# A change to a kernel

A Trainium2 kernel in raw Bass. Each change is traced through the code before it is run; then its result is given, and at the end why.

## The inputs

From the reference program:

~~~python
D_MODEL = 2048
BATCH = 1
SEQ = 256
DEPTH = 1
EPS = 1e-6
NEG_INF = -1e30
FORCE = 1e9
ROPE_THETA = 500000.0
Q_BLOCK = 128
MLA_HEADS = 16
MLA_NOPE = 128
MLA_ROPE = 64
MLA_QK = MLA_NOPE + MLA_ROPE
MLA_V = 128
MLA_Q_RANK = 512
MLA_KV_RANK = 512
NSA_HEADS = 16
NSA_GROUPS = 4
NSA_HPG = NSA_HEADS // NSA_GROUPS
NSA_DK = 192
NSA_DV = 128
NSA_ROPE = NSA_DK // 4
CMP_LEN = 32
CMP_STRIDE = 16
CMP_HIDDEN_K = 4 * NSA_DK
CMP_HIDDEN_V = 4 * NSA_DV
SLC_LEN = 64
SLC_TOPK = 16
WINDOW = 512
SLC_Q_CHUNK = 32
N_BRANCHES = 2
D_FF = -(-8 * D_MODEL // (3 * 256)) * 256
IN_SIZES = (
    MLA_Q_RANK, MLA_KV_RANK, MLA_ROPE,
    NSA_HEADS * NSA_DK,
    NSA_GROUPS * NSA_DK, NSA_GROUPS * NSA_DV,
    NSA_GROUPS * NSA_DK, NSA_GROUPS * NSA_DV,
    NSA_GROUPS * NSA_DK, NSA_GROUPS * NSA_DV,
    NSA_HEADS * 3,
    N_BRANCHES * D_MODEL,
)
D_IN = sum(IN_SIZES)
kernel_name = "hybrid_mla_nsa_gated_swiglu"
~~~

The reference program's inputs, by name, type and shape:

~~~text
x: float32 [1, 256, 2048]
attn_norm_g: float32 [1, 2048]
w_in: float32 [1, 2048, 12144]
mla_q_lat_g: float32 [1, 512]
mla_kv_lat_g: float32 [1, 512]
mla_w_uq: float32 [1, 512, 3072]
mla_w_uk: float32 [1, 512, 2048]
mla_w_uv: float32 [1, 512, 2048]
mla_q_norm_g: float32 [1, 192]
mla_k_norm_g: float32 [1, 192]
nsa_q_norm_g: float32 [1, 192]
nsa_k_norm_g: float32 [1, 3, 192]
cmp_pe_k: float32 [1, 32, 192]
cmp_pe_v: float32 [1, 32, 128]
cmp_k_w1: float32 [1, 6144, 768]
cmp_k_b1: float32 [1, 768]
cmp_k_w2: float32 [1, 768, 192]
cmp_k_b2: float32 [1, 192]
cmp_v_w1: float32 [1, 4096, 512]
cmp_v_b1: float32 [1, 512]
cmp_v_w2: float32 [1, 512, 128]
cmp_v_b2: float32 [1, 128]
w_proj_mla: float32 [1, 2048, 2048]
w_proj_nsa: float32 [1, 2048, 2048]
w_out: float32 [1, 2048, 2048]
ffn_norm_g: float32 [1, 2048]
w_ffn_gate: float32 [1, 2048, 5632]
w_ffn_up: float32 [1, 2048, 5632]
w_ffn_down: float32 [1, 5632, 2048]
~~~

## The kernel

This version passes the check below. Parts that the changes do not touch are left out, as marked.

~~~python
from contextlib import ExitStack, nullcontext
import concourse.bass as bass
from concourse import mybir
F32 = mybir.dt.float32
F32R = mybir.dt.float32r
BF16 = mybir.dt.bfloat16
ALU = mybir.AluOpType
ACT = mybir.ActivationFunctionType
AXX = mybir.AxisListType.X
P = 128
D = 2048
SEQ = 256
TT = SEQ // P
KD = D // P
EPS = 1e-6
HEADS, GROUPS = 16, 4
HPG = HEADS // GROUPS
DK, DV = 192, 128
RANK = 512
MLA_NOPE, MLA_ROT, NSA_ROT = 128, 64, 48
CMP_LEN, CMP_STRIDE = 32, 16
NCMP = (SEQ - CMP_LEN) // CMP_STRIDE + 1
CROWS = GROUPS * NCMP
HID_K, HID_V = 4 * DK, 4 * DV
HALF = DK // 2
D_FF = -(-8 * D // (3 * 256)) * 256
KF = D_FF // P
N = 512
NT = D // N
FT = D_FF // N
# ... lines 31 to 34 left out
O_Q = O_KR + MLA_ROT
O_KC = O_Q + HEADS * DK
# ... lines 37 to 47 left out
NCONST, NFIRST = 22, 5
class Step:
    def __init__(self, kind, kinds=(), bank=None, which=None, tile=None, pair=None, slot=None, job=None, lo=None, hi=None,
                 weight=None, col=None, lhs=None, chunk=None, m=None, width=None, rows=None, step=0, start=0,
                 first=False, last=False, off=None, w=None, c0=None, c1=None, h=None):
        self.kind, self.kinds, self.bank, self.which, self.tile, self.pair = kind, kinds, bank, which, tile, pair
        self.slot, self.job, self.lo, self.hi, self.h = slot, job, lo, hi, h
        self.weight, self.col, self.lhs, self.chunk, self.m, self.width, self.rows = weight, col, lhs, chunk, m, width, rows
        self.step, self.start, self.first, self.last = step, start, first, last
        self.off, self.w, self.c0, self.c1 = off, w, c0, c1
        self.base, self.per, self.ahead = {}, {}, None
class Phase:
    def __init__(self, steps, times=1):
        self.steps, self.times = steps, times
# ... lines 62 to 80 left out
def count(s, i, kind, more=0):
    n, per = s.base.get(kind, 0) + more, s.per.get(kind, 0)
    return i * per + n if per else n
def wait(eng, sem, value):
    if isinstance(value, int) and value <= 0:
        return
    eng.wait_ge(sem, value)
def tile_units(out, weight, col, lhs, chunks, width, per_unit, rows=P, k0=0, **about):
    steps = []
    for c in range(0, chunks, per_unit):
        m = min(per_unit, chunks - c)
        steps.append(Step("unit", ("unit",), bank=out, weight=weight, col=col, lhs=lhs, chunk=k0 + c, m=m,
                          width=width, rows=rows, first=c == 0, last=c + m == chunks, **about))
    return steps
def weave(units, extras):
    steps = []
    for k, u in enumerate(units):
        steps.append(u)
        steps += extras.get(k, [])
    for k in sorted(extras):
        if k >= len(units):
            steps += extras[k]
    return steps
def done(bank, what, **about):
    return Step("done_" + what, ("tile" + bank,), bank=bank, **about)
# ... lines 106 to 111 left out
def turn_heads(which, a, b, before=0):
# ... lines 113 to 128 left out
    return extras
def merge_extras(*many):
    out = {}
    for e in many:
        for k, v in e.items():
# ... lines 134 to 171 stand in the diff
    u += tile_units("B", "mla_w_uv", 0, "ckv", 4, N, 2, step=N)
    u += tile_units("A", "w_in", O_GM, "x", KD, N, 2, step=N)
    ex = {1: [done("A", "mla_k"), k_sq("mla")],
          2: [k_scale("mla")],
          3: [done("B", "mla_q", h=0), q_sq("mla", 0)],
# ... lines 177 to 181 left out
    u = tile_units("A", "ks_kw", 0, "x", KD, 2 * DK, 2, step=DK)
    u += tile_units("B", "vs_vw", 0, "x", KD, 2 * DV, 4, step=DV)
    u += tile_units("A", "w_in", O_Q, "x", KD, 2 * DK, 2, step=4 * DK)
    u += tile_units("B", "w_in", O_Q + 2 * DK, "x", KD, 2 * DK, 2, step=4 * DK)
    u += tile_units("A", "w_proj_mla", 0, "om", KD, N, 2, step=N)
    ex = {7: [done("A", "nsa_k"), k_sq("nsa")],
# ... lines 188 to 196 left out
    def merged(back):
        u = tile_units("A", "w_in", O_GM + D, "x", KD, N, 2, step=N, start=0 if not back else N)
        u += tile_units("B", "w_proj_nsa", 0, "on", KD, N, 2, step=N, start=0 if not back else N)
        ex = {7: [done("A", "gate_n")], 15: [Step("done_y_n", ("tileB", "merged"), bank="B", tile=back)]}
# ... lines 201 to 207 left out
    for n in range(NT):
        bank = "AB"[n % 2]
        what, t = ("turn_h", n - 1) if n else ("turn_merged", NT - 1)
        ex = {k + 1: [Step(what, ("fill", "sfill"), pair=k, tile=t)] for k in range(2)}
        g += weave(tile_units(bank, "w_out", n * N, "m", KD, N, 2), ex) + [done(bank, "h", tile=n)]
    phases.append(Phase(g))
    def ffn(back):
        u = tile_units("A", "w_ffn_gate", 0, "x", KD, N, 2, step=N, start=N if back else 0)
        u += tile_units("B", "w_ffn_up", 0, "x", KD, N, 2, step=N, start=N if back else 0)
        ex = {7: [Step("done_ff_gate", ("tileA", "ff"), bank="A")], 15: [done("B", "ff_up")]}
# ... lines 218 to 228 left out
        bank = "AB"[n % 2]
        u = tile_units(bank, "w_ffn_down", n * N, "ff", KF, N, 2)
        ex = {2: [Step("turn_ff", ("fill", "sfill"), pair=0, tile=FT - 1)], 3: [Step("turn_ff", ("fill", "sfill"), pair=1, tile=FT - 1)]} if n == 0 else {}
# ... lines 232 to 234 left out
def build(nc, A, out):
    PH = schedule()
    with ExitStack() as ctx:
        def sem(name):
            return ctx.enter_context(nc.semaphore(name))
# ... lines 240 to 247 left out
        def sb(name, shape, dt=F32):
# ... lines 249 to 257 left out
        rot = sb("rot", [P, 4, 128])
        ident = sb("ident", [P, P])
        identb = sb("identb", [P, P], BF16)
        maskb = sb("maskb", [P, P], BF16)
        cmaskb = sb("cmaskb", [P, TT, GROUPS, CROWS], BF16)
        cos_n = sb("cos_n", [P, TT, NSA_ROT // 2])
        sin_n = sb("sin_n", [P, TT, NSA_ROT // 2])
        cos_c = sb("cos_c", [CROWS, NSA_ROT // 2])
        sin_c = sb("sin_c", [CROWS, NSA_ROT // 2])
        g_head = sb("g_head", [P, 6, DK])
# ... lines 268 to 281 left out
        x_sb = over("x_sb", [P, TT, D], F32, 16)
        rows_sb = over("rows_sb", [2 * KD, P], F32, 32)
        pe_k_sb = over("pe_k_sb", [CMP_LEN, DK], F32, 32.5)
        pe_v_sb = over("pe_v_sb", [CMP_LEN, DV], F32, 33.25)
        fk = [over(f"fk_{p}", [HALF, 2 * CMP_LEN, CROWS], F32R, 16 + 15 * k) for k, p in enumerate(("hi", "lo"))]
        fv = [over(f"fv_{p}", [P, CMP_LEN, CROWS], F32R, 46 + 7.5 * k) for k, p in enumerate(("hi", "lo"))]
        lat = over("lat", [P, TT, 2, RANK], F32, 61)
        kv = over("kv", [P, TT, 1280], F32, 69)
        kc_turned = over("kc_turned", [HALF, GROUPS, 2, SEQ], F32, 79)
        vc_turned = over("vc_turned", [P, GROUPS, SEQ], F32, 87)
        flat = over("flat", [P, CMP_LEN, CROWS], F32, 91)
        g_lat = over("g_lat", [P, 2, RANK], F32, 98.5)
        cos_m = over("cos_m", [P, TT, MLA_ROT // 2], F32, 102.5)
        sin_m = over("sin_m", [P, TT, MLA_ROT // 2], F32, 102.75)
        peT_k = over("peT_k", [HALF, 2, CMP_LEN], F32, 103)
        peT_v = over("peT_v", [P, CMP_LEN], F32, 103.25)
        hid = over("hid", [CROWS, HID_K + HID_V], F32, 69)
        hid_a = over("hid_a", [CROWS, HID_K + HID_V], F32, 74)
        b1 = over("b1", [CROWS, HID_K + HID_V], F32, 79)
        hT = [over(f"hT_{p}", [P, 10, CROWS], F32R, 84 + 2.5 * k) for k, p in enumerate(("hi", "lo"))]
        kc = over("kc", [CROWS, DK], F32, 89)
# ... lines 303 to 320 left out
        S, TP, OP, QT = ps[4], ps[5], ps[6], ps[7]
        rx, hrx, msx = small[:, 0:2], small[:, 2:4], small[:, 4:6]
        ms, rs = small[:, 8:24], small[:, 24:40]
        mhalf = small[:, 40:56]
        mx, nm, sm, rc = small[:, 56:59], small[:, 59:62], small[:, 62:65], small[:, 65:68]
        hss, rh, rh2 = small[:, 72:80], small[:, 80:82], small[:, 82:84]
# ... lines 327 to 332 left out
        const = sem("const")
        const0 = sem("const0")
        bias_in = sem("bias_in")
        x_in = [sem(f"x_in{q}") for q in range(NT)]
        xt_in = sem("xt_in")
        ready = sem("ready")
        loaded = [sem(f"loaded{k}") for k in range(RING)]
        hi_made, split, used = sem("hi_made"), sem("split"), sem("used")
# ... lines 341 to 347 stand in the diff
        turned, pt_out, valued, o_hi, o_free = sem("turned"), sem("pt_out"), sem("valued"), sem("o_hi"), sem("o_free")
        act_tmp, dve_tmp = {}, {}
        acted = {k: sem("acted_" + k) for k in ("hidden_k", "hidden_v", "gate_m", "gate_n", "ff", "krg")}
        made = {k: sem("made_" + k) for k in ("hidden_k", "hidden_v", "cmp_k", "cmp_v", "merged", "h", "ff", "gates", "arg_k", "arg_v")}
        cmp_normed = sem("cmp_normed")
        h_rstd = sem("h_rstd")
        h_ms, h_pow, cmp_rstd = sem("h_ms"), sem("h_pow"), sem("cmp_rstd")
        out_ready, stored = sem("out_ready"), sem("stored")
# ... lines 356 to 365 left out
        def pieces(u, i, k):
            r0, r1 = u.chunk * u.rows, (u.chunk + u.m) * u.rows
            step = u.step
            dst = raw[0:u.rows, k, 0:u.m * u.width].rearrange("p (c n) -> p c n", c=u.m)
            def src(name, col, width):
# ... lines 371 to 390 left out
        def halves(u):
            b = BANK[u.bank]
            if u.lhs == "fk":
                return [(0, 0, 512, b[0]), (0, 512, HID_K, b[1])]
# ... lines 395 to 407 stand in the diff
                    sp.dma_start(dst, src).then_inc(loaded[k], 16)
        for n, ph in enumerate(PH):
            us = [s for s in ph.steps if s.kind == "unit"]
            nxt = []
# ... lines 412 to 431 left out
        def split_hi(act, s, i, more, rows, n):
            k = slot_of(s, more)
            act.wait_ge(loaded[k], load_count(s, i, more))
            wait(act, used, count(s, i, "unit", more + 1 - RING))
            nc.scalar.activation(whi[0:rows, k, 0:n], raw[0:rows, k, 0:n], ACT.Copy).then_inc(hi_made, 1)
        def split_lo(dve, s, i, more, rows, n):
            k = slot_of(s, more)
            wait(dve, hi_made, count(s, i, "unit", more + 1))
            nc.vector.tensor_tensor(wlo[0:rows, k, 0:n], raw[0:rows, k, 0:n], whi[0:rows, k, 0:n].bitcast(F32),
                                    ALU.subtract).then_inc(split, 1)
        FB = [QT, TP, S, OP]
        PAIRED = ("turn_merged", "turn_h", "turn_ff")
        def bank_of_queries(s):
# ... lines 445 to 450 stand in the diff
            b = [(0, P, 0), (P, 3 * P, 1)]
            return b + [(3 * P, 3 * P + CROWS, s.job % 2)] if s.which == "nsa" else b
        def order(s):
            if s.which == "mla":
                return (0, 1)
# ... lines 456 to 480 stand in the diff
                wait(act, filled, count(s, i, "fill", 1))
                for c in range(src.shape[1]):
                    kw = {"scale": gain[:, c:c + 1]} if gain is not None else {}
                    ins = copy(hi[:, c, :], src[:, c, :], **kw)
                ins.then_inc(fill_hi, 1)
            first = True
            for s, i in walk(act, PH):
                k = s.kind
                if k == "unit":
                    if first:
                        for m in range(AHEAD):
                            split_hi(act, s, i, m, P, SLOT)
                        first = False
                    if s.ahead:
                        split_hi(act, s, i, AHEAD, *s.ahead)
                elif k == "turn_x":
                    f = FB[s.bank][:, :].rearrange("p (c n) -> p c n", c=2)
                    act.wait_ge(fill_out, 1)
# ... lines 499 to 510 stand in the diff
                                                   ACT.Tanh, scale=hrx[:, t:t + 1])
                    ins.then_inc(free[s.bank], 1)
                elif k == "done_lat":
                    act.wait_ge(used, count(s, i, "unit"))
                    for t in range(TT):
                        ins = copy(lat[:, t, s.which, :], BANK[s.bank][t][:, :], scale=rx[:, t:t + 1])
                    ins.then_inc(free[s.bank], 1)
                elif k == "turn_kc":
                    wait(act, filled, count(s, i, "fill", 1))
                    copy(kc_turned[:, s.slot, :, :].rearrange("p c n -> p (c n)"), QT[0:HALF, :]).then_inc(fill_out, 1)
# ... lines 521 to 541 stand in the diff
                    copy(hT[0][:, s.c0:s.c1, :], QT[:, 0:n * CROWS].rearrange("p (c n) -> p c n", c=n)).then_inc(fill_hi, 1)
                elif k == "turn_cmp":
                    wait(act, filled, count(s, i, "fill", 1))
                    copy(kcT[:], QT[0:HALF, 0:2 * CROWS].rearrange("p (c n) -> p c n", c=2)).then_inc(fill_out, 1)
                elif k == "done_mla_k":
                    act.wait_ge(used, count(s, i, "unit"))
                    for t in range(TT):
                        ins = copy(qk_m[:, t, 4:8, 0:MLA_NOPE], BANK[s.bank][t][:, :].rearrange("p (h n) -> p h n", h=HPG))
                    ins.then_inc(free[s.bank], 1)
                elif k == "done_mla_q":
                    act.wait_ge(used, count(s, i, "unit"))
                    for t in range(TT):
                        ins = copy(qk_m[:, t, s.h:s.h + 2, :], BANK[s.bank][t][:, 0:2 * DK].rearrange("p (h n) -> p h n", h=2))
                    ins.then_inc(free[s.bank], 1)
                elif k == "done_mla_v":
                    act.wait_ge(used, count(s, i, "unit"))
# ... lines 558 to 560 left out
                elif k in ("done_nsa_k", "done_nsa_q"):
                    act.wait_ge(used, count(s, i, "unit"))
                    h0 = 4 if k == "done_nsa_k" else s.h
                    for t in range(TT):
                        ins = copy(qk_n[:, t, h0:h0 + 2, :], BANK[s.bank][t][:, 0:2 * DK].rearrange("p (h n) -> p h n", h=2),
                                   scale=rx[:, t:t + 1])
                    ins.then_inc(free[s.bank], 1)
                elif k == "done_nsa_v":
                    act.wait_ge(used, count(s, i, "unit"))
                    for t in range(TT):
                        ins = copy(v_n[:, t, :, :], BANK[s.bank][t][:, 0:2 * DV].rearrange("p (h n) -> p h n", h=2),
                                   scale=rx[:, t:t + 1])
# ... lines 573 to 608 left out
                elif k == "turn_merged":
                    hi = mT[0]
# ... lines 611 to 633 left out
                elif k == "done_down":
                    act.wait_ge(free[s.bank], count(s, i, "tile" + s.bank, 1))
                    cols = slice(s.tile * N, (s.tile + 1) * N)
                    act.dma_start(out.rearrange("(t p) n -> p t n", p=P)[:, :, cols], h[:, :, cols]).then_inc(stored, 16)
            act.wait_ge(stored, 16 * NT)
        @block.vector
        def _(dve):
            def fence():
                nc.vector.drain()
            def turn_split(s, i, src, hi, lo, gain=None):
                wait(dve, fill_hi, count(s, i, "sfill", 1))
# ... lines 645 to 650 left out
                ins.then_inc(fill_out, 1)
            def square_sum(x, acc, j):
                wide = not isinstance(j, int)
                nc.vector.tensor_tensor_reduce(j if wide else junk[0:x.shape[0], j, 0:x.shape[1]], x, x, 1.0, 0.0, ALU.mult, ALU.add, acc)
                if wide:
# ... lines 656 to 668 stand in the diff
                if k == "unit":
                    if first:
                        for m in range(AHEAD):
                            split_lo(dve, s, i, m, P, SLOT)
                        first = False
                    if s.ahead:
                        split_lo(dve, s, i, AHEAD, *s.ahead)
                elif k == "setup":
                    dve.wait_ge(filled, 1)
                    nc.vector.tensor_copy(gcols[:], QT[:, 0:2 * KD])
                    nc.vector.tensor_copy(peT_k[:], QT[0:HALF, 32:96].rearrange("p (c n) -> p c n", c=2))
                    nc.vector.tensor_copy(peT_v[:], QT[:, 96:128]).then_inc(fill_out, 1)
                elif k == "turn_x":
# ... lines 682 to 691 stand in the diff
                    fence()
                    gv = gsig.rearrange("p (t h b) -> p t h b", t=TT, b=3)
                    for j in range(2):
# ... lines 695 to 703 stand in the diff
                    else:
                        c = int(s.which[1])
                        src, pe = kc_turned[:, :, c, :], peT_k[:, c, :]
                    for half in range(2):
                        a = src[:, :, half * CMP_STRIDE:half * CMP_STRIDE + NCMP * CMP_STRIDE].rearrange("p g (b l) -> p l g b", l=CMP_STRIDE)
                        l0 = half * CMP_STRIDE
                        ins = nc.vector.tensor_tensor(flat[0:n, l0:l0 + CMP_STRIDE, :].rearrange("p l (g b) -> p l g b", g=GROUPS), a,
# ... lines 711 to 722 stand in the diff
                    for t in range(TT):
                        square_sum(lat[:, t, s.which, :], ms[:, t:t + 1], rot[:].rearrange("p a n -> p (a n)"))
# ... lines 725 to 732 stand in the diff
                    ins.then_inc(scaled, 1)
                elif k == "turn_lat":
# ... lines 735 to 743 stand in the diff
                        w = min(512, n - o)
                        ins = nc.vector.tensor_tensor(hid[:, c0 + o:c0 + o + w], BANK[s.bank][b][0:CROWS, 0:w], b1[:, c0 + o:c0 + o + w], ALU.add)
                    ins.then_inc(free[s.bank], 1)
                    fence()
                    nc.vector.tensor_tensor(a, x, x, ALU.mult)
# ... lines 749 to 759 stand in the diff
                    wait(dve, fill_hi, count(s, i, "sfill", 1))
                    nc.vector.tensor_tensor(hT[1][:, s.c0:s.c1, :], QT[:, 0:n * CROWS].rearrange("p (c n) -> p c n", c=n),
                                            hT[0][:, s.c0:s.c1, :].bitcast(F32), ALU.subtract).then_inc(fill_out, 1)
                elif k == "done_cmp_k":
                    dve.wait_ge(used, count(s, i, "unit"))
                    nc.vector.tensor_tensor(kc[:], BANK[s.bank][0][0:CROWS, 0:DK], b2[:, 0:DK], ALU.add).then_inc(free[s.bank], 1)
                    fence()
                    square_sum(kc[:], ms[0:CROWS, 0:1], 0)
                    fence()
                    nc.vector.tensor_scalar(ms[0:CROWS, 0:1], ms[0:CROWS, 0:1], 1.0 / DK, EPS, ALU.mult, ALU.add).then_inc(made["cmp_k"], 1)
                elif k == "done_cmp_v":
                    dve.wait_ge(used, count(s, i, "unit"))
                    nc.vector.tensor_tensor(v_c[:], BANK[s.bank][0][0:CROWS, 0:DV], b2[:, DK:], ALU.add).then_inc(free[s.bank], 1)
                elif k == "cmp_norm":
                    dve.wait_ge(cmp_rstd, 1)
                    nc.vector.scalar_tensor_tensor(out=kc[:], in0=kc[:], scalar=rs[0:CROWS, 0:1], in1=g_head[0:CROWS, 3, :],
                                                   op0=ALU.mult, op1=ALU.mult)
                    fence()
                    hw = NSA_ROT // 2
                    x1, x2 = kc[:, 0:hw], kc[:, hw:2 * hw]
                    t = [rot[0:CROWS, 2, 32 * q:32 * q + hw] for q in range(4)]
                    for q, (xx, cs) in enumerate(((x1, cos_c), (x2, sin_c), (x2, cos_c), (x1, sin_c))):
                        nc.vector.tensor_tensor(t[q], xx, cs[:], ALU.mult)
                    fence()
                    nc.vector.tensor_tensor(x1, t[0], t[1], ALU.subtract)
                    nc.vector.tensor_tensor(x2, t[2], t[3], ALU.add).then_inc(cmp_normed, 1)
                    fence()
                elif k == "gains":
                    dve.wait_ge(const, 16 * (NCONST - NFIRST))
# ... lines 789 to 792 left out
                    def rotation(table, cos, sin, g, start, hw):
                        for n, (cs, g0) in enumerate(((cos, start), (sin, start + hw), (cos, start + hw), (sin, start))):
                            nc.vector.tensor_tensor(table[:, n, :, :], cs[:], g_head[:, g, g0:g0 + hw].unsqueeze(1).to_broadcast([P, TT, hw]), ALU.mult)
                    with_query(1, 0, slice(MLA_NOPE, DK), slice(0, MLA_NOPE))
                    for kg in (3, 4, 5):
                        with_query(kg, 2, slice(0, NSA_ROT), slice(NSA_ROT, DK))
# ... lines 799 to 804 stand in the diff
                    fence()
                    nc.vector.tensor_tensor(kr[:], kr[:], g_head[:, 1, MLA_NOPE:DK].unsqueeze(1).to_broadcast([P, TT, MLA_ROT]), ALU.mult)
                    fence()
                    x1, x2 = kr[:, :, 0:hw], kr[:, :, hw:2 * hw]
                    q4 = [junk[:, q, 0:TT * hw].rearrange("p (t n) -> p t n", t=TT) for q in range(4)]
# ... lines 810 to 815 left out
                elif k == "k_sq":
                    X = head_view(s.which)[0]
                    dve.wait_ge(free["A"], count(s, i, "tileA"))
# ... lines 819 to 829 left out
                elif k == "k_scale":
                    X = head_view(s.which)[0]
# ... lines 832 to 840 left out
                elif k == "q_sq":
                    X = head_view(s.which)[0]
# ... lines 843 to 936 left out
                        ins = nc.vector.scalar_tensor_tensor(out=ft[:, t, :], in0=ft[:, t, :], scalar=1.0, in1=BANK["A"][t][:, :],
                                                             op0=ALU.add, op1=ALU.mult)
# ... lines 939 to 943 left out
                        ins = nc.vector.scalar_tensor_tensor(out=ft[:, t, :], in0=ft[:, t, :], scalar=hs2[:, t:t + 1], in1=BANK["B"][t][:, :],
                                                             op0=ALU.mult, op1=ALU.mult)
# ... lines 946 to 956 left out
        def _(pool):
            def fence():
                nc.gpsimd.drain()
            def rsqrt(dst, src, n, rows=P):
                return nc.gpsimd.tensor_tensor(dst, src, mhalf[0:rows, 0:n], ALU.pow)
            def rotate(X, h0, start, hw, tables, before):
# ... lines 963 to 971 left out
                nc.gpsimd.tensor_tensor(x2, t[2], t[3], ALU.add).then_inc(roped, 1)
# ... lines 973 to 975 left out
            pool.wait_ge(ms_x, 1)
            rsqrt(rx, msx, TT).then_inc(x_rstd, 1)
            pool.wait_ge(const, 16 * (NCONST - NFIRST))
            for s, i in walk(pool, PH):
                k = s.kind
                if k == "lat_a":
                    pool.wait_ge(ms_ready, count(s, i, "ms", 1))
                    rsqrt(rs[:, 0:TT], ms[:, 0:TT], TT).then_inc(rstd_ready, 1)
                elif k == "done_cmp_k":
                    pool.wait_ge(made["cmp_k"], 1)
                    rsqrt(rs[0:CROWS, 0:1], ms[0:CROWS, 0:1], 1, CROWS).then_inc(cmp_rstd, 1)
                elif k == "h_norm":
                    pool.wait_ge(h_ms, 1)
                    rsqrt(rh, msh, TT).then_inc(h_pow, 1)
                elif k == "k_sq":
                    n = TT * (HPG if s.which == "mla" else 2)
                    pool.wait_ge(ms_ready, count(s, i, "ms", 1))
                    rsqrt(rs[:, 0:n], ms[:, 0:n], n).then_inc(rstd_ready, 1)
# ... lines 994 to 1000 left out
                elif k == "k_scale" and s.which == "nsa":
                    pool.wait_ge(scaled, count(s, i, "scale", 1))
                    rotate(qk_n, 4, 0, NSA_ROT // 2, (cos_n[:], sin_n[:], cos_n[:], sin_n[:]), None)
                elif k == "q_sq":
                    X, _, tables, start, hw = head_view(s.which)
                    b = bank_of_queries(s)
                    pool.wait_ge(free[b], count(s, i, "tile" + b))
# ... lines 1008 to 1016 left out
        def _(pe):
# ... lines 1018 to 1024 left out
            for s, i in walk(pe, PH):
                k = s.kind
                if k in PAIRED:
                    pe.wait_ge(fill_out, count(s, i, "fill", -1))
                elif "fill" in s.kinds and k not in ("setup", "turn_x"):
                    pe.wait_ge(fill_out, count(s, i, "fill"))
# ... lines 1031 to 1044 stand in the diff
                    pe.wait_ge(split, count(s, i, "unit", 1))
                    sl = slot_of(s)
                    outs = halves(s)
                    M_ = CROWS if s.lhs in ("fk", "fv", "hk", "hv") else P
                    for c in range(s.m):
                        first, last = s.first and c == 0, s.last and c == s.m - 1
                        for t, c0, c1, bank in outs:
                            dst = bank[0:M_, 0:c1 - c0]
# ... lines 1053 to 1057 left out
                    ins.then_inc(used, 1)
                elif k == "setup":
                    pe.wait_ge(const0, 16 * NFIRST)
# ... lines 1061 to 1091 left out
                elif k == "turn_heads":
                    X = head_view(s.which)[0]
# ... lines 1094 to 1154 left out
                    pe.wait_ge(free["B"], count(s, i, "tileB"))
# ... lines 1156 to 1177 left out
    c["cos_c"], c["sin_c"] = tables(np.tile(end, GROUPS), NSA_ROT)
# ... lines 1179 to 1197 left out
~~~

## The check

Each version is built for the chip and then run in the instruction-level simulator with its race detector on. The run must end, and the outputs must be finite and agree with the reference within bounds. A version can fail by a data race, a semaphore race, a deadlock, NaN or inf, wrong values, a read of memory that it has not written, or a refusal by the build. The simulator fills memory that was never written with NaN and refuses most reads of bytes that still belong to an earlier tile. The race detector takes semaphore waits and drains, with what follows from them, as order. Queue order serves between TensorE's matmuls and transposes, except in the row-tile case below; on another engine it does not order a compute instruction's write after an earlier compute instruction's read, whatever the distance. It also counts as data races, when nothing orders them, two engines on one PSUM bank and 32-partition quadrant, reads included; two matmuls from different row tiles of one tiling mode into one bank and quadrant; and two Pool instructions in which different Q7 cores both read or both write the same 16 partitions, the cores being counted from each operand's start partition. A wait on an engine's compute instruction covers its earlier compute instructions. Most reads of SBUF or PSUM bytes last written under another tensor's name are refused, padding included.

## Change 1, to the kernel above

~~~diff
--- before.py
+++ after.py
@@ -134,38 +134,49 @@
             out.setdefault(k, []).extend(v)
     return out
 def schedule():
-    phases = [Phase([Step("setup", ("fill",))] +
-                    [Step("turn_x", ("fill", "sfill"), pair=c, bank=c % 4) for c in range(KD // 2)])]
-    b = tile_units("A", "w_in", O_KC, "x", KD, N, 2) + [done("A", "kv", off=0, w=N)]
-    b += tile_units("B", "w_in", O_KC + N, "x", KD, N, 2) + [done("B", "kv", off=N, w=N)]
+    def turn_x(c):
+        return Step("turn_x", ("fill", "sfill"), pair=c, bank=c % 4)
+    first = tile_units("A", "w_in", O_KC, "x", KD, N, 2)
+    for c, u in enumerate(first):
+        u.pair = c
+    ex = {c: [turn_x(c + 2)] for c in range(KD // 2 - 2)}
+    for q in range(NT):
+        ex[q + NT] = ex.get(q + NT, []) + [Step("x_squares", tile=q)]
+    b = [Step("setup", ("fill",)), turn_x(0), turn_x(1)] + weave(first, ex)
+    b += weave(tile_units("B", "w_in", O_KC + N, "x", KD, N, 2),
+               {0: [Step("x_ms")], 2: [done("A", "kv", off=0, w=N)], 3: [Step("gains")]}) + [done("B", "kv", off=N, w=N)]
     b += tile_units("A", "w_in", O_KC + 2 * N, "x", KD, 256, 4) + [done("A", "kv", off=2 * N, w=256)]
-    krg = tile_units("B", "kr_gates", 0, "x", KD, MLA_ROT + 3 * HEADS, 8)
-    b += krg + [done("B", "krg")]
-    cq = tile_units("A", "w_in", 0, "x", KD, N, 2)
-    b += weave(cq, {0: [Step("turn_kc", ("fill",), slot=0)], 1: [Step("turn_kc", ("fill",), slot=1)],
-                    2: [Step("turn_kc", ("fill",), slot=2), Step("turn_vc", ("fill",), slot=0)],
-                    3: [Step("turn_vc", ("fill",), slot=1), Step("flat", ("flat",), which="v")], 4: [Step("turn_kc", ("fill",), slot=3)],
-                    5: [Step("flat", ("flat",), which="k0")], 6: [Step("flat", ("flat",), which="k1")]})
+    b += tile_units("B", "kr_gates", 0, "x", KD, MLA_ROT + 3 * HEADS, 8) + [done("B", "krg")]
+    def flat(which):
+        return [[Step("flat_make", ("flat_make",), which=which)], [Step("flat_hi", ("flat_hi",), which=which)],
+                [Step("flat_lo", ("flat_lo",), which=which)]]
+    def turned(kind, slot):
+        return [Step("turn_" + kind, ("fill",), slot=slot)]
+    k0, k1, v = flat("k0"), flat("k1"), flat("v")
+    b += weave(tile_units("A", "w_in", 0, "x", KD, N, 2),
+               {0: turned("kc", 0), 1: turned("kc", 1), 2: turned("kc", 2), 3: turned("kc", 3) + k0[0], 4: k0[1],
+                5: k0[2] + k1[0], 6: k1[1] + turned("vc", 0), 7: k1[2] + turned("vc", 1)})
     b += [done("A", "lat", which=0)]
-    phases.append(Phase(b))
+    def lat_turn(which, pair):
+        return [Step("turn_lat", ("fill", "sfill"), which=which, pair=pair)]
+    fk = tile_units("B", "cmp_k_w1", 0, "fk", CMP_LEN * 2, HID_K, 1, rows=HALF)
+    ckv = tile_units("A", "w_in", RANK, "x", KD, N, 2)
+    ex = {4: [Step("lat_a", ("ms",), which=0)], 7: [Step("lat_b", ("scale",), which=0)], 10: lat_turn(0, 0), 12: lat_turn(0, 1),
+          14: v[0], 17: v[1], 20: v[2], 24: [Step("load_b")], 26: [Step("shared_key")]}
+    for n in range(5):
+        ex.setdefault(12 + 10 * n, []).append(ckv[n])
+    b += weave(fk, ex)
     fv = tile_units("B", "cmp_v_w1", 0, "fv", CMP_LEN, HID_V, 2)
-    c = weave(fv, {1: [Step("gains")], 2: [Step("lat_a", ("ms",), which=0)], 5: [Step("lat_b", ("scale",), which=0)],
-                   8: [Step("turn_lat", ("fill", "sfill"), which=0, pair=0)], 10: [Step("turn_lat", ("fill", "sfill"), which=0, pair=1)],
-                   12: [Step("load_b")]})
-    fk = tile_units("A", "cmp_k_w1", 0, "fk", CMP_LEN * 2, HID_K, 1, rows=HALF)
-    c += weave(fk, {0: [done("B", "hidden_v")],
-                    20: [Step("turn_hidden", ("fill", "sfill"), c0=6, c1=10)]})
-    ckv = tile_units("B", "w_in", RANK, "x", KD, N, 2)
+    w2k = tile_units("A", "cmp_k_w2", 0, "hk", HID_K // P, DK, 3)
     w2v = tile_units("A", "cmp_v_w2", 0, "hv", HID_V // P, DV, 4)
-    w2k = tile_units("A", "cmp_k_w2", 0, "hk", HID_K // P, DK, 3)
-    c += weave(ckv, {0: [done("A", "hidden_k")], 1: w2v + [done("A", "cmp_v")],
-                     4: [Step("turn_hidden", ("fill", "sfill"), c0=0, c1=4)], 5: [Step("turn_hidden", ("fill", "sfill"), c0=4, c1=6)],
-                     6: w2k + [done("A", "cmp_k")],
-                     7: [done("B", "lat", which=1), Step("cmp_norm", ("cmp_norm",)), Step("lat_a", ("ms",), which=1),
-                         Step("lat_b", ("scale",), which=1),
-                         Step("turn_lat", ("fill", "sfill"), which=1, pair=0), Step("turn_lat", ("fill", "sfill"), which=1, pair=1),
-                         Step("turn_cmp", ("fill",))]})
-    phases.append(Phase(c))
+    b += [done("B", "hidden_k"), ckv[5], Step("tanh", which="k")]
+    b += weave(fv, {0: [ckv[6]], 1: [Step("gelu", which="k")], 2: [ckv[7], done("A", "lat", which=1)],
+                    3: [Step("turn_hidden", ("fill", "sfill"), c0=0, c1=4)], 4: [Step("turn_hidden", ("fill", "sfill"), c0=4, c1=6)],
+                    5: [Step("lat_a", ("ms",), which=1)], 6: w2k + [done("A", "cmp_k")], 7: [Step("lat_b", ("scale",), which=1)],
+                    8: [Step("cmp_norm", ("cmp_norm",))], 9: lat_turn(1, 0), 10: lat_turn(1, 1), 12: [Step("turn_cmp", ("fill",))]})
+    b += [done("B", "hidden_v"), Step("tanh", which="v"), Step("gelu", which="v"), Step("turn_hidden", ("fill", "sfill"), c0=6, c1=10)]
+    b += w2v + [done("A", "cmp_v")]
+    phases = [Phase(b)]
     u = tile_units("A", "mla_w_uk", 0, "ckv", 4, N, 2, step=N)
     u += tile_units("B", "mla_w_uq", 0, "cq", 4, 2 * DK, 2, step=4 * DK)
     u += tile_units("A", "mla_w_uq", 2 * DK, "cq", 4, 2 * DK, 2, step=4 * DK)
@@ -341,7 +352,7 @@
         free = {"A": sem("freeA"), "B": sem("freeB")}
         filled, fill_hi, fill_out = sem("filled"), sem("fill_hi"), sem("fill_out")
         ms_ready, rstd_ready, scaled, roped = sem("ms_ready"), sem("rstd_ready"), sem("scaled"), sem("roped")
-        x_rstd = sem("x_rstd")
+        x_rstd, half_rstd = sem("x_rstd"), sem("half_rstd")
         ms_x = sem("ms_x")
         flat_made, flat_hi, flat_out = sem("flat_made"), sem("flat_hi"), sem("flat_out")
         scored, negmax, exped, probs = sem("scored"), sem("negmax"), sem("exped"), sem("probs_ready")
@@ -395,13 +406,34 @@
             if u.lhs in ("fv", "hk", "hv"):
                 return [(0, 0, u.width, b[0])]
             return [(t, 0, u.width, b[t]) for t in range(TT)]
+        consts = (
+            (rows_sb[0:KD, :], A["attn_norm_g"].rearrange("(c p) -> c p", p=P)),
+            (rows_sb[KD:2 * KD, :], A["ffn_norm_g"].rearrange("(c p) -> c p", p=P)),
+            (pe_k_sb[:], A["cmp_pe_k"]), (pe_v_sb[:], A["cmp_pe_v"]), (ident[:], A["ident"]),
+            (identb[:], A["identb"]), (maskb[:], A["maskb"]),
+            (cmaskb[:], A["cmaskb"].rearrange("(t p) g c -> p t g c", p=P)),
+            (cos_m[:], A["cos_m"].rearrange("(t p) c -> p t c", p=P)), (sin_m[:], A["sin_m"].rearrange("(t p) c -> p t c", p=P)),
+            (cos_n[:], A["cos_n"].rearrange("(t p) c -> p t c", p=P)), (sin_n[:], A["sin_n"].rearrange("(t p) c -> p t c", p=P)),
+            (cos_c[:], A["cos_c"]), (sin_c[:], A["sin_c"]),
+            (g_head[:, 0, :], A["mla_q_norm_g"].partition_broadcast(P)), (g_head[:, 1, :], A["mla_k_norm_g"].partition_broadcast(P)),
+            (g_head[:, 2, :], A["nsa_q_norm_g"].partition_broadcast(P)),
+            (g_head[:, 3, :], A["nsa_k_norm_g"][0].partition_broadcast(P)),
+            (g_head[:, 4, :], A["nsa_k_norm_g"][1].partition_broadcast(P)),
+            (g_head[:, 5, :], A["nsa_k_norm_g"][2].partition_broadcast(P)),
+            (g_lat[:, 0, :], A["mla_q_lat_g"].partition_broadcast(P)), (g_lat[:, 1, :], A["mla_kv_lat_g"].partition_broadcast(P)),
+        )
+        assert len(consts) == NCONST
         @block.sync
         def _(sp):
-            for q in range(NT):
-                sp.dma_start(x_sb[:, :, q * N:(q + 1) * N], A["x"].rearrange("(t p) n -> p t n", p=P)[:, :, q * N:(q + 1) * N]).then_inc(x_in[q], 16)
             for u, i in walk(sp, PH):
                 if u.kind != "unit":
                     continue
+                q = u.pair
+                if q is not None and q < NT:
+                    sp.dma_start(x_sb[:, :, q * N:(q + 1) * N], A["x"].rearrange("(t p) n -> p t n", p=P)[:, :, q * N:(q + 1) * N]).then_inc(x_in[q], 16)
+                elif q == NT:
+                    for dst, src in consts[NFIRST:]:
+                        sp.dma_start(dst, src).then_inc(const, 16)
                 k = slot_of(u)
                 wait(sp, split, count(u, i, "unit", 1 - RING))
                 for dst, src in pieces(u, i, k):
@@ -445,6 +477,12 @@
             return "AB"[(s.h == 0) == (s.which == "mla")]
         def head_view(which):
             return (qk_m, qkT_m, rot_m, MLA_NOPE, MLA_ROT // 2) if which == "mla" else (qk_n, qkT_n, rot_n, 0, NSA_ROT // 2)
+        def flat_part(s, part):
+            if s.which == "v":
+                return fv[part][:]
+            return fk[part][:, int(s.which[1])::2, :]
+        def hidden_cols(which):
+            return slice(0, HID_K) if which == "k" else slice(HID_K, HID_K + HID_V)
         def query(s):
             return s.job if s.which == "mla" else s.job // 2
         def branches(s):
@@ -456,25 +494,8 @@
             return (1, 2, 0) if s.job % 2 else (0, 1, 2)
         @block.scalar
         def _(act):
-            consts = (
-                (rows_sb[0:KD, :], A["attn_norm_g"].rearrange("(c p) -> c p", p=P)),
-                (rows_sb[KD:2 * KD, :], A["ffn_norm_g"].rearrange("(c p) -> c p", p=P)),
-                (pe_k_sb[:], A["cmp_pe_k"]), (pe_v_sb[:], A["cmp_pe_v"]), (ident[:], A["ident"]),
-                (identb[:], A["identb"]), (maskb[:], A["maskb"]),
-                (cmaskb[:], A["cmaskb"].rearrange("(t p) g c -> p t g c", p=P)),
-                (cos_m[:], A["cos_m"].rearrange("(t p) c -> p t c", p=P)), (sin_m[:], A["sin_m"].rearrange("(t p) c -> p t c", p=P)),
-                (cos_n[:], A["cos_n"].rearrange("(t p) c -> p t c", p=P)), (sin_n[:], A["sin_n"].rearrange("(t p) c -> p t c", p=P)),
-                (cos_c[:], A["cos_c"]), (sin_c[:], A["sin_c"]),
-                (g_head[:, 0, :], A["mla_q_norm_g"].partition_broadcast(P)), (g_head[:, 1, :], A["mla_k_norm_g"].partition_broadcast(P)),
-                (g_head[:, 2, :], A["nsa_q_norm_g"].partition_broadcast(P)),
-                (g_head[:, 3, :], A["nsa_k_norm_g"][0].partition_broadcast(P)),
-                (g_head[:, 4, :], A["nsa_k_norm_g"][1].partition_broadcast(P)),
-                (g_head[:, 5, :], A["nsa_k_norm_g"][2].partition_broadcast(P)),
-                (g_lat[:, 0, :], A["mla_q_lat_g"].partition_broadcast(P)), (g_lat[:, 1, :], A["mla_kv_lat_g"].partition_broadcast(P)),
-            )
-            assert len(consts) == NCONST
-            for n, (dst, src) in enumerate(consts):
-                act.dma_start(dst, src).then_inc(const0 if n < NFIRST else const, 16)
+            for dst, src in consts[:NFIRST]:
+                act.dma_start(dst, src).then_inc(const0, 16)
             def copy(dst, src, **kw):
                 return nc.scalar.activation(dst, src, ACT.Copy, **kw)
             def turn_split(s, i, src, hi, gain=None):
@@ -499,12 +520,13 @@
                     turn_split(s, i, f, xT_hi[:, 2 * s.pair:2 * s.pair + 2, :], gcols[:, 2 * s.pair:2 * s.pair + 2])
                 elif k == "done_kv":
                     act.wait_ge(x_rstd, 1)
-                    act.wait_ge(used, count(s, i, "unit"))
+                    act.wait_ge(used, KD // 2 if s.off == 0 else count(s, i, "unit"))
                     for t in range(TT):
                         ins = copy(kv[:, t, s.off:s.off + s.w], BANK[s.bank][t][:, 0:s.w], scale=rx[:, t:t + 1])
                     ins.then_inc(free[s.bank], 1)
                 elif k == "done_krg":
                     act.wait_ge(used, count(s, i, "unit"))
+                    act.wait_ge(half_rstd, 1)
                     for t in range(TT):
                         copy(kr[:, t, :], BANK[s.bank][t][:, 0:MLA_ROT], scale=rx[:, t:t + 1])
                         ins = nc.scalar.activation(gsig[:, t * 48:t * 48 + 48], BANK[s.bank][t][:, MLA_ROT:MLA_ROT + 48],
@@ -521,21 +543,15 @@
                 elif k == "turn_vc":
                     wait(act, filled, count(s, i, "fill", 1))
                     copy(vc_turned[:, 2 * s.slot:2 * s.slot + 2, :].rearrange("p c n -> p (c n)"), QT[:, :]).then_inc(fill_out, 1)
-                elif k == "flat":
-                    act.wait_ge(flat_made, count(s, i, "flat", 1))
-                    if s.which == "v":
-                        copy(fv[0][:], flat[:]).then_inc(flat_hi, 1)
-                    else:
-                        c = int(s.which[1])
-                        copy(fk[0][:, c::2, :], flat[0:HALF]).then_inc(flat_hi, 1)
+                elif k == "flat_hi":
+                    act.wait_ge(flat_made, count(s, i, "flat_make"))
+                    copy(flat_part(s, 0), flat[0:P if s.which == "v" else HALF]).then_inc(flat_hi, 1)
                 elif k == "turn_lat":
                     turn_split(s, i, QT[:, :].rearrange("p (c n) -> p c n", c=2), latT[s.which][0][:, 2 * s.pair:2 * s.pair + 2, :])
-                elif k in ("done_hidden_k", "done_hidden_v"):
-                    kk = k[-1]
-                    cols = slice(0, HID_K) if kk == "k" else slice(HID_K, HID_K + HID_V)
-                    act.wait_ge(made["arg_" + kk], 1)
-                    nc.scalar.activation(hid_a[:, cols], hid_a[:, cols], ACT.Tanh,
-                                         scale=0.7978845608028654).then_inc(acted["hidden_" + kk], 1)
+                elif k == "tanh":
+                    act.wait_ge(made["arg_" + s.which], 1)
+                    a = hid_a[:, hidden_cols(s.which)]
+                    nc.scalar.activation(a, a, ACT.Tanh, scale=0.7978845608028654).then_inc(acted["hidden_" + s.which], 1)
                 elif k == "turn_hidden":
                     wait(act, filled, count(s, i, "fill", 1))
                     n = s.c1 - s.c0
@@ -656,13 +672,6 @@
                     fence()
             nc.vector.memset(junk[:, 0, 0:8], 0.0).then_inc(o_free, 1)
             fence()
-            for q in range(NT):
-                dve.wait_ge(x_in[q], 16)
-                for t in range(TT):
-                    square_sum(x_sb[:, t, q * N:(q + 1) * N], hss[:, t * NT + q:t * NT + q + 1], rot[:].rearrange("p a n -> p (a n)"))
-            nc.vector.tensor_reduce(msx, hss.rearrange("p (t n) -> p t n", t=TT), AXX, ALU.add)
-            fence()
-            nc.vector.tensor_scalar(msx, msx, 1.0 / D, EPS, ALU.mult, ALU.add).then_inc(ms_x, 1)
             first = True
             for s, i in walk(dve, PH):
                 k = s.kind
@@ -682,10 +691,18 @@
                     f = FB[s.bank][:, :].rearrange("p (c n) -> p c n", c=2)
                     c0 = 2 * s.pair
                     turn_split(s, i, f, xT_hi[:, c0:c0 + 2, :], xT_lo[:, c0:c0 + 2, :], gcols[:, c0:c0 + 2])
-                    if s.pair == KD // 2 - 1:
-                        dve.wait_ge(x_rstd, 1)
-                        nc.vector.tensor_scalar(hrx, rx, 0.5, None, ALU.mult)
-                        fence()
+                elif k == "x_squares":
+                    dve.wait_ge(x_in[s.tile], 16)
+                    q = s.tile
+                    for t in range(TT):
+                        square_sum(x_sb[:, t, q * N:(q + 1) * N], hss[:, t * NT + q:t * NT + q + 1], rot[:].rearrange("p a n -> p (a n)"))
+                elif k == "x_ms":
+                    nc.vector.tensor_reduce(msx, hss.rearrange("p (t n) -> p t n", t=TT), AXX, ALU.add)
+                    fence()
+                    nc.vector.tensor_scalar(msx, msx, 1.0 / D, EPS, ALU.mult, ALU.add).then_inc(ms_x, 1)
+                elif k == "done_kv" and s.off == 0:
+                    dve.wait_ge(x_rstd, 1)
+                    nc.vector.tensor_scalar(hrx, rx, 0.5, None, ALU.mult).then_inc(half_rstd, 1)
                 elif k == "done_krg":
                     dve.wait_ge(free[s.bank], count(s, i, "tile" + s.bank, 1))
                     nc.vector.tensor_scalar(gsig, gsig, 0.5, 0.5, ALU.mult, ALU.add)
@@ -695,9 +712,9 @@
                         for t in range(TT):
                             nc.vector.tensor_copy(gates[:, :, j, t:t + 1], gv[:, t, :, 1 + j:2 + j])
                         nc.vector.tensor_copy(gates[:, :, j, 2:3], gv[:, j, :, 0:1])
-                elif k == "flat":
+                elif k == "flat_make":
                     dve.wait_ge(fill_out, count(s, i, "fill"))
-                    wait(dve, flat_out, count(s, i, "flat"))
+                    wait(dve, flat_out, count(s, i, "flat_lo"))
                     n = P if s.which == "v" else HALF
                     if s.which == "v":
                         src, pe = vc_turned, peT_v[:, :]
@@ -711,12 +728,10 @@
                                                       pe[:, l0:l0 + CMP_STRIDE].unsqueeze(2).unsqueeze(3).to_broadcast([n, CMP_STRIDE, GROUPS, NCMP]),
                                                       ALU.add)
                     ins.then_inc(flat_made, 1)
-                    dve.wait_ge(flat_hi, count(s, i, "flat", 1))
-                    if s.which == "v":
-                        hi, lo = fv[0][:], fv[1][:]
-                    else:
-                        hi, lo = fk[0][:, c::2, :], fk[1][:, c::2, :]
-                    nc.vector.tensor_tensor(lo, flat[0:n], hi.bitcast(F32), ALU.subtract).then_inc(flat_out, 1)
+                elif k == "flat_lo":
+                    dve.wait_ge(flat_hi, count(s, i, "flat_hi"))
+                    nc.vector.tensor_tensor(flat_part(s, 1), flat[0:P if s.which == "v" else HALF], flat_part(s, 0).bitcast(F32),
+                                            ALU.subtract).then_inc(flat_out, 1)
                 elif k == "lat_a":
                     b = "AB"[s.which]
                     dve.wait_ge(free[b], count(s, i, "tile" + b))
@@ -725,8 +740,6 @@
                     nc.vector.tensor_scalar(ms[:, 0:2], ms[:, 0:2], 1.0 / RANK, EPS, ALU.mult, ALU.add).then_inc(ms_ready, 1)
                 elif k == "lat_b":
                     dve.wait_ge(rstd_ready, count(s, i, "ms"))
-                    if s.which == 0:
-                        dve.wait_ge(const, 16 * (NCONST - NFIRST))
                     for t in range(TT):
                         ins = nc.vector.scalar_tensor_tensor(out=lat[:, t, s.which, :], in0=lat[:, t, s.which, :], scalar=rs[:, t:t + 1],
                                                              in1=g_lat[:, s.which, :], op0=ALU.mult, op1=ALU.mult)
@@ -735,9 +748,9 @@
                     p2 = slice(2 * s.pair, 2 * s.pair + 2)
                     turn_split(s, i, QT[:, :].rearrange("p (c n) -> p c n", c=2), latT[s.which][0][:, p2, :], latT[s.which][1][:, p2, :])
                 elif k in ("done_hidden_k", "done_hidden_v"):
-                    kk = k[-1]
-                    c0, n = (0, HID_K) if kk == "k" else (HID_K, HID_V)
-                    x, a = hid[:, c0:c0 + n], hid_a[:, c0:c0 + n]
+                    cols = hidden_cols(k[-1])
+                    c0, n = cols.start, cols.stop - cols.start
+                    x, a = hid[:, cols], hid_a[:, cols]
                     dve.wait_ge(used, count(s, i, "unit"))
                     dve.wait_ge(bias_in, 64)
                     for b, o in enumerate(range(0, n, 512)):
@@ -749,11 +762,13 @@
                     fence()
                     nc.vector.tensor_scalar(a, a, 0.044715, 1.0, ALU.mult, ALU.add)
                     fence()
-                    nc.vector.tensor_tensor(a, a, x, ALU.mult).then_inc(made["arg_" + kk], 1)
-                    dve.wait_ge(acted["hidden_" + kk], 1)
+                    nc.vector.tensor_tensor(a, a, x, ALU.mult).then_inc(made["arg_" + k[-1]], 1)
+                elif k == "gelu":
+                    x, a = hid[:, hidden_cols(s.which)], hid_a[:, hidden_cols(s.which)]
+                    dve.wait_ge(acted["hidden_" + s.which], 1)
                     nc.vector.tensor_scalar(a, a, 0.5, 0.5, ALU.mult, ALU.add)
                     fence()
-                    nc.vector.tensor_tensor(x, a, x, ALU.mult).then_inc(made["hidden_" + kk], 1)
+                    nc.vector.tensor_tensor(x, a, x, ALU.mult).then_inc(made["hidden_" + s.which], 1)
                     fence()
                 elif k == "turn_hidden":
                     n = s.c1 - s.c0
@@ -799,6 +814,8 @@
                     rotation(rot_m, cos_m, sin_m, 0, MLA_NOPE, MLA_ROT // 2)
                     rotation(rot_n, cos_n, sin_n, 2, 0, NSA_ROT // 2)
                     fence()
+                elif k == "shared_key":
+                    dve.wait_ge(free["B"], count(s, i, "tileB"))
                     hw = MLA_ROT // 2
                     for t in range(TT):
                         square_sum(kr[:, t, :], ms_kr[:, t:t + 1], t)
@@ -1031,14 +1048,18 @@
                 if k == "unit":
                     if s.first:
                         wait(pe, free[s.bank], count(s, i, "tile" + s.bank))
-                        if s.lhs != "x" or s.weight == "w_ffn_gate":
+                        if s.pair is not None:
+                            pe.wait_ge(fill_out, 2 + s.pair)
+                        elif s.lhs != "x" or s.weight == "w_ffn_gate":
                             wait(pe, fill_out, count(s, i, "fill"))
                             if s.lhs in ("fk", "fv"):
-                                pe.wait_ge(flat_out, 1 if s.lhs == "fv" else 3)
+                                pe.wait_ge(flat_out, 3 if s.lhs == "fv" else 2)
                             if s.lhs in ("om", "on"):
                                 pe.wait_ge(o_free, count(s, i, "head", 1))
                         else:
                             wait(pe, fill_out, 1 + KD // 2)
+                    elif s.pair is not None:
+                        pe.wait_ge(fill_out, 2 + s.pair)
                     elif s.lhs in ("ff", "m") or s.weight == "w_ffn_gate":
                         if s.chunk >= (KF if s.lhs == "ff" else KD) - 4:
                             wait(pe, fill_out, count(s, i, "fill"))
~~~

### Trace

1. Hunks in order.
   - `schedule`: the first two phases become one. `turn_x` is woven into the `O_KC` units, and `x_squares`, `x_ms`, `gains`, `shared_key`, `tanh` and `gelu` become steps. `flat` splits into make/hi/lo. fk moves to bank B, and the second latent (`ckv`, `which=1`) moves from B to A.
   - Semaphores: `half_rstd` is added.
   - Sync block: x quarters are issued before units 0 to 3, and 17 constants before unit 4.
   - Helpers: `flat_part` and `hidden_cols`.
   - ACT: only 5 constants remain; `done_kv`, `done_krg`, flat and tanh are altered.
   - DVE: the x sum of squares moves into steps, `hrx` moves to `done_kv`, flat and gelu are split, the `const` wait leaves `lat_b`, and `shared_key` separates from `gains`.
   - PE: per-pair `fill_out` waits, and `flat_out` thresholds of 3 and 2.

2. First tile. `setup` makes fill 1 and `turn_x(0)` fill 2, so unit c waiting on `fill_out` of `2 + s.pair` has pair c: unit 0 waits 2, unit 4 waits 6, unit 7 waits 9. `turn_x(c + 2)` follows unit c for c = 0 to 5, and pairs 0 and 1 come before the units, so every pair precedes its unit. Later x tiles wait for `1 + KD // 2` = 9, which agrees. Can the loads lock? Pair 7 follows unit 5 and needs quarter 3, issued at unit 3, before SP meets any ring wait on a split. No cycle is visible. The `turn_x` PE lines are left out, but its fill base, 1 + c, is unchanged.

3. Statistics of x. `x_squares` for tiles 0 to 3 follow units 4 to 7, and `x_ms` follows unit 0 of the B tile. Is `hss` drained before the reduce? The wide form of `square_sum` ends in `fence()`, so it is. Pool waits `ms_x` and raises `x_rstd`. ACT meets `done_kv` only after B unit 2, with `used` at `KD // 2` = 8, exactly the A units. DVE reaches `x_ms` before it, so ACT's wait can be met. `hrx` is read at `done_krg` after `half_rstd` reaches 1.

4. Constants. 22 - 5 = 17 DMAs give 272, which is what `gains` awaits. `gains`, which waits on `const`, precedes both `lat_b` steps on DVE, as it did before, so the removed wait is not needed. `shared_key` at fk unit 26 waits `free["B"]` at 2 (the second kv tile and krg), covering ACT's writes of `kr`.

5. Flat pieces. The order is k0, k1, v. `k1[0]` follows `k0[2]`, so its `flat_out` wait is 1; v waits 2. fk needs 2 and fv needs 3, matching the thresholds. ACT's `flat_hi` waits on the count of makes before it: 1, 2, 3. Can `fk_hi` (from 16 KiB) overwrite `x_sb` (16 to 32 KiB) while it is read? DVE's squares precede `flat_made`, and PE's transposes precede the fills those makes await. Closed. The wait of `load_b` is left out.

6. Second latent. It now ends as `done("A", "lat", which=1)`, but `lat_a` still has `b = "AB"[s.which]`, hence B. That wait is on `free["B"]` at 3 (kv, krg, hidden_k), and DVE itself made the third increment. Is ACT's copy into `lat[:, t, 1, :]` then unordered with DVE's read? ACT walks `done_lat` at fv index 2, then `turn_hidden` at 3 and 4, each raising `fill_hi`. DVE executes `wait(dve, fill_hi, count(s, i, "sfill", 1))` for those before `lat_a` at index 5. A wait on an ACT compute instruction covers its earlier compute instructions, so the stale bank name does no harm here.

7. Shared columns of `ms` and `rs`. The new order is `lat_a` at fv 5, `w2k + [done("A", "cmp_k")]` at 6, `lat_b` at 7, `cmp_norm` at 8. Formerly `done_cmp_k` and `cmp_norm`, with its wait on `cmp_rstd`, stood before `lat_a(1)`. Are the bytes the same?
   - DVE at `lat_a`: `square_sum(..., ms[:, t:t + 1], ...)`, then `ms[:, 0:2]` and `ms_ready`.
   - Pool at `lat_a`: `rsqrt(rs[:, 0:TT], ms[:, 0:TT], TT)` reads `ms` columns 0 and 1 and writes `rs` columns 0 and 1.
   - DVE at `done_cmp_k`: `square_sum(kc[:], ms[0:CROWS, 0:1], 0)` writes column 0, partitions 0 to 59 (CROWS = 4 * 15).
   - Pool at `done_cmp_k`: `rsqrt(rs[0:CROWS, 0:1], ms[0:CROWS, 0:1], 1, CROWS)` writes `rs` column 0 on the same partitions.
   
   Column 0 of both buffers is shared on partitions 0 to 59.

8. Does anything order DVE's second write of `ms` after Pool's first read? `done_cmp_k` on DVE waits only on `used`. The splits between wait `hi_made` from ACT. The w2k units need `fill_out` from `turn_hidden`, `free["A"]` at 4 from ACT's second latent, and `split`. None of these follows Pool's `lat_a` result. The one wait that does, `dve.wait_ge(rstd_ready, count(s, i, "ms"))`, is in `lat_b`, after the overwrite. DVE's drains order only DVE. The Trainium skill's overview says engines run in parallel and synchronise only through semaphores, so the read and the write are unordered: a data race on `ms`.

9. The second buffer. Pool's `cmp_k` rsqrt waits only `made["cmp_k"]`, which DVE raises before `lat_b`. DVE in `lat_b` then reads `rs[:, t:t + 1]` as its scalar, t = 0 included, after `rstd_ready` reaches 2, which Pool's earlier `lat_a` instruction meets. Pool's write of `rs[0:60, 0:1]` is therefore unordered with that read. If the write lands first, the first token tile's latent rows 0 to 59 are scaled by the compressed key's rstd: finite wrong values as well. `cmp_norm` waits `cmp_rstd` only afterwards.

10. The remaining places. `arg_k` to `tanh` to `gelu` is chained by `made` and `acted`, and `hid` keeps its fences. `turn_hidden` of chunks 0 to 6 follows the k gelu, and chunks 6 to 10 follow the v one. PSUM: fk holds B while `ckv` uses A, and fv uses B while w2k uses A after the latent frees it. No bank is shared.

11. Weighing. The stale B in `lat_a` is harmless through `fill_hi`. The interleaving of `lat_a`, `cmp_k` and `lat_b` over one `ms`/`rs` column lacks any wait in both buffers, on every schedule, since no semaphore path exists. The detector should meet the `ms` pair first, DVE against Pool, ahead of any comparison of values. The forecast is a data race.

Verdict before the run: it fails with a data race (chance of passing: 4 in 100).

### Result

The version failed with a data race.

~~~text
RaceCondition: Single-core race (core 0)
WRITE(small_74) without proper synchronization with prior op READ(small_74) which is Pool instruction #9, but this WRITE is only synchronized with Pool instructions through #8.
Prior Instruction I-5709 :  PL TensorTensor wait:S[ms_ready]>=2 out=[dt.float32@small_74_set+24:[[208, 128], [1, 2]]] in=[dt.float32@small_74_set+8:[[208, 128], [1, 2]], dt.float32@small_74_set+40:[[208, 128], [1, 2]]] op=AluOpType.pow  update:S[rstd_ready]++1
Current Instruction I-4228 : DVE TENSOR_TENSOR_REDUCE out=[dt.float32@junk_71_set:[[768, 60], [1, 192]], dt.float32@small_74_set+8:[[208, 60], [1, 1]]] in=[dt.float32@kc_102_set:[[192, 60], [1, 192]], dt.float32@kc_102_set:[[192, 60], [1, 192]], 0, 1] isa_opcode=174 verify=True op_name=TENSOR_TENSOR_REDUCE rd1_en=True subdim=0 shape=CustomDveShape.TTSS imm2=0.0 row=1 perf_max=0 stateful=False 
~~~

## Trying a fix

Steps 7 to 9 found it: Pool I-5709 (`ms_ready` >= 2, `lat_a`) reads `small` +8, `ms` column 0; DVE I-4228 (`kc`, 60 partitions) overwrites it, synchronized through Pool #8, not #9. Moving `lat_b` before `w2k` restores the `rstd_ready` wait and protects `rs` too.

~~~diff
--- before.py
+++ after.py
@@ -173,5 +173,5 @@
     b += weave(fv, {0: [ckv[6]], 1: [Step("gelu", which="k")], 2: [ckv[7], done("A", "lat", which=1)],
                     3: [Step("turn_hidden", ("fill", "sfill"), c0=0, c1=4)], 4: [Step("turn_hidden", ("fill", "sfill"), c0=4, c1=6)],
-                    5: [Step("lat_a", ("ms",), which=1)], 6: w2k + [done("A", "cmp_k")], 7: [Step("lat_b", ("scale",), which=1)],
+                    5: [Step("lat_a", ("ms",), which=1)], 6: [Step("lat_b", ("scale",), which=1)] + w2k + [done("A", "cmp_k")],
                     8: [Step("cmp_norm", ("cmp_norm",))], 9: lat_turn(1, 0), 10: lat_turn(1, 1), 12: [Step("turn_cmp", ("fill",))]})
     b += [done("B", "hidden_v"), Step("tanh", which="v"), Step("gelu", which="v"), Step("turn_hidden", ("fill", "sfill"), c0=6, c1=10)]
~~~

DVE now waits for `rstd_ready` at 2 before `done_cmp_k` overwrites `ms`, and its `lat_b` reads of `rs` precede `made["cmp_k"]`, which Pool awaits before overwriting. Unit order and semaphore totals stay unchanged, and Pool needs nothing later for its result, so no new cycle appears. The remaining risk is a hidden overlap: `turn_lat` and `turn_cmp` now write while fv units run, and their buffers' placement is left out. A pass is likely. Chance of passing: 83 in 100.

The patched version passed the check.

The pass confirms for the simulator that both buffers are ordered: `ms` by DVE's `rstd_ready` wait, now before `done_cmp_k`, and `rs` by Pool's wait on `made["cmp_k"]`, which DVE now raises after `lat_b`; the patched version was not run on a chip. It cures the fault. It gives up having `w2k` and `done_cmp_k` between `lat_a` and `lat_b` on DVE. The stale `b = "AB"[s.which]` in `lat_a` remains: both latents now end in bank A, and the second one's read is ordered not by that wait but by DVE's waits on later ACT instructions, among them the `fill_hi` waits that step 6 names and the `hi_made` waits of the splits between.

## Why change 1 failed

The deciding rule, from the check's statement, is that a write must be ordered after another engine's earlier read by semaphore waits and drains, or by what follows from them. Before the change, `done_cmp_k` and `cmp_norm`, which waits `cmp_rstd`, preceded `lat_a` of the second latent, and `lat_b` of the first had already waited for that latent's rsqrt.

The Trainium skill's architecture page calls unsynchronised concurrent access a real hazard, so a chip could compute a wrong rstd; not run.

The trace in hindsight. Steps 7 and 8 decided it.

One wording in step 8 is false: "The one wait that does". `cmp_norm`'s wait on `cmp_rstd` also covers that Pool instruction; it too comes after the overwrite, so the finding stands. Step 1 is also wrong twice: the first three phases, not the first two, become one, and `gains` was already a step. Neither slip touches the finding.

Step 9's `rs` pair follows from the code but is not in the message; the patched version orders it too. Step 10's "No bank is shared" rests on the left-out `BANK` definition, and step 5 left `load_b` unseen. The patched version's pass shows no fault from either in the simulator.

To carry over. When steps are re-interleaved, list the scratch columns each one shares across engines, and check that some wait, or what follows from one, still orders each column's next writer after its last reader on another engine.
